# A change to a kernel

A Trainium2 kernel in raw Bass. Each change is traced through the code before it is run; then its result is given, and at the end why.

## The inputs

From the reference program:

~~~python
D_MODEL = 1024
BATCH = 1
SEQ = 256
DEPTH = 2
N_A_LAYERS = DEPTH // 2
N_B_LAYERS = DEPTH - N_A_LAYERS
N_META = 16
EPS = 1e-6
NEG_INF = -1e30
D_FF = 2816
GLA_HEADS = 4
GLA_DK = D_MODEL // 2 // GLA_HEADS
GLA_DV = D_MODEL // GLA_HEADS
GLA_QK = GLA_HEADS * GLA_DK
GLA_V = GLA_HEADS * GLA_DV
GLA_RANK = 16
GLA_TAU = 16.0
GLA_IN = 2 * GLA_QK + 2 * GLA_V + GLA_RANK
CHUNK = 64
N_Q_HEADS = 16
N_KV_HEADS = 4
HEAD_DIM = 64
GROUP = N_Q_HEADS // N_KV_HEADS
WINDOW = 128
ROT_DIM = HEAD_DIM // 4
ROPE_THETA = 500000.0
DEPTH_2 = 1
HG_HEADS = 4
HG_DK = 128
HG_DV = 128
HG_KEY_WIDTH = HG_HEADS * HG_DK
HG_WIDTH = HG_HEADS * HG_DV
HG_CHUNK = 64
MB_HEADS = 8
MB_DH = 64
MB_WIDTH = MB_HEADS * MB_DH
MB_BLOCK = 256
MB_TOPK = 3
MB_QCHUNK = 16
REL_BUCKETS = 32
REL_MAX_DIST = 128
N_GROUPS = 4
EXPERTS_PER_GROUP = 8
N_EXPERTS = N_GROUPS * EXPERTS_PER_GROUP
TOP_K = 2
EXPERT_HIDDEN = 512
MOE_BLOCK = 128
DN_ALPHA = (2.0 * DEPTH_2) ** 0.25
DN_BETA = (8.0 * DEPTH_2) ** -0.25
def setup_inputs(seed=0):
    out = dict(first_inputs(seed))
    for name, value in second_inputs(seed + 1).items():
        if name != "x":
            out[name + "_2"] = value
    return out
def setup_inputs(seed=0):
    import zlib
    import numpy as np
    out = dict(_drawn_inputs(seed))
    spreads = {}
    factors = {'gla_norm': 2.706,
     'kv_norm': 3.182,
     'swa_sinks': 8.0,
     'b_in_2': 8.0,
     'lb_logits_2': 7.995,
     'hg_norm_g_2': 3.565,
     'rel_bias_2': 3.22,
     'b_group_2': 38.335,
     'b_expert_2': 24.197,
     'ln2_b_2': 2.809}
    for name, (base, spread) in spreads.items():
        noise = np.random.default_rng([zlib.crc32(name.encode()), seed]).standard_normal(out[name].shape)
        drawn = base * np.exp(spread * noise) if base else spread * noise
        out[name] = __import__('jax').numpy.asarray(drawn.astype(out[name].dtype))
    for name, factor in factors.items():
        out[name] = (out[name] * factor).astype(out[name].dtype)
    return out
~~~

## The kernel

This version passes the check below. Parts that the changes do not touch are left out, as marked.

~~~python
from contextlib import ExitStack
import numpy as np
import concourse.bass as bass
from concourse import mybir
F32 = mybir.dt.float32
F32R = mybir.dt.float32r
I32 = mybir.dt.int32
U32 = mybir.dt.uint32
ALU = mybir.AluOpType
ACT = mybir.ActivationFunctionType
AX = mybir.AxisListType.X
P = 128
D = 1024
KT = D // P
SEQ = 256
META = 16
TA = SEQ + META
FF = 2816
FT = FF // P
EPS = 1e-6
LN_EPS = 1e-5
GH, GDK, GDV, CH = 4, 128, 256, 64
RANK = 16
NEG = -1e30
ALPHA = float(2.0 ** 0.25)
NE, EH = 32, 512
ARENA = 19008
SLOTS = 64
QUAD = 4 * SLOTS
MAXB = NE + 2 * SEQ // SLOTS
SWA_ROW = P + SEQ + 2 * META
MOBA_ROW = P + SEQ
RAW = 2
PARTS = 4
UNIT = 2 * KT * P
OUT_UNIT = FT * P
# ... lines 37 to 42 stand in the diff
                  ("swa0", P + META), ("swa1", SEQ + META), ("ninf", SEQ), ("onehot", 384)):
    C_COLS[_name] = (sum(n for _, n in C_COLS.values()), _n)
NC_COLS = sum(n for _, n in C_COLS.values())
LEVELS = [64, 32, 16, 8, 4, 2, 1, 0]
P_COLS = {}
for _name, _n in (("gains", 96), ("kv_norm", KT), ("b_gate", GH), ("gla_norm", 2), ("w_lr", KT * RANK),
                  ("w_gate", GH * GDK), ("b_in", 44), ("lb_logits", 8), ("hg_norm", 4), ("ln1_g", KT), ("ln1_b", KT),
                  ("w_route", KT * 36), ("b_route", 36), ("rel_bias", 8), ("sinks", 32)):
    P_COLS[_name] = (sum(n for _, n in P_COLS.values()), _n)
NP_COLS = sum(n for _, n in P_COLS.values())
def constants():
    c = {k: np.zeros((P, n), np.float32) for k, (_, n) in C_COLS.items()}
    i = np.arange(P)
    c["ident"][i, i] = 1
    c["ones"][:] = 1
    d = i % 64
    part = np.where(d < 8, i + 8, i - 8)
    m = i[d < 16]
    c["rot"][part[m], m] = 1
    s, t = i[:, None], i[None, :]
    c["pairmask"][:] = (s // CH == t // CH) & (s <= t)
    c["upper"][:] = s < t
    c["iota"][:] = np.arange(2 * SLOTS)
    col = np.arange(TA)
    c["reset_g"][:] = col % CH != 0
    c["reset_h"][:] = np.arange(SEQ) % P != 0
    inv = np.float32(500000.0) ** (-np.arange(0, 16, 2, dtype=np.float32) / np.float32(16))
    pos = np.where(col < SEQ, col + META, col - SEQ).astype(np.float32)
    ang = pos[None, :] * inv[d % 8][:, None]
    c["cos"][:] = np.where((d < 16)[:, None], np.cos(ang), 1)
    c["sin"][:] = np.where((d < 8)[:, None], -np.sin(ang), np.where((d < 16)[:, None], np.sin(ang), 0))
    own = np.where(t <= s, 0, NEG)
    c["swa0"][:, :P] = own
    c["swa1"][:, :P] = np.where(t > s, 0, NEG)
    c["swa1"][:, P:2 * P] = own
    c["ninf"][:, :] = np.where(np.arange(SEQ)[None, :] <= P + s, 0, NEG)
    dist = 255 - np.arange(384)
    dd = np.maximum(dist, 1).astype(np.float32)
    log_part = 16 + (np.log(dd / np.float32(16)) / np.float32(np.log(8.0)) * np.float32(16)).astype(np.int32)
    bucket = np.where(dist < 16, dist, np.minimum(log_part, 31))
    c["onehot"][:32] = (bucket[None, :] == np.arange(32)[:, None]) & (dist >= 0)[None, :]
    table = np.concatenate([c[k] for k in C_COLS], axis=1)
    levels = np.zeros((P, len(LEVELS), P), np.float32)
    for n, h in enumerate(LEVELS):
        if h:
            levels[:, n] = (s // (2 * h) == t // (2 * h)) & (s % (2 * h) < h) & (t % (2 * h) >= h)
        else:
            levels[:, n] = s == t
# ... lines 91 to 102 left out
    def at(self, i, it=0, body=0):
        b = self.banks[i % len(self.banks)]
        return b, self.base[b] + i // len(self.banks) + it * (body // len(self.banks))
def two_blocks(nc, xT, w_units, w_out_units, w_gate_up, w_down, table, levels, params, rows, out):
    ctx = ExitStack()
    with ctx:
        def sb(name, shape, dt=F32):
            return ctx.enter_context(nc.sbuf_tensor(name, shape, dt))
        def sem(name):
            return ctx.enter_context(nc.semaphore(name))
# ... lines 113 to 130 left out
        with before_moe as early:
            def eb(name, shape, dt=F32):
                return early.enter_context(nc.sbuf_tensor(name, shape, dt))
# ... lines 134 to 140 left out
        late = sb("late", [P, 3 * PIECE])
        m_low = sb("m_low", [P, 2 * D], F32R)
        moe = sb("moe", [P, RAW * OUT_UNIT + 2 * PARTS * HALF + ARENA - 7 * PIECE - 2 * D])
        soon = sb("soon", [P, 4 * PIECE])
        meta_i = sb("meta_i", [1, MAXB + 8], I32)
        ps = [ctx.enter_context(nc.psum_tensor(f"ps{b}", [P, 512], F32)) for b in range(8)]
        ln1_rows = nc.dram_tensor("ln1_rows", [1, 2 * D], F32, kind="Internal").ap()
        bias_rows = nc.dram_tensor("bias_rows", [8, P * 384], F32, kind="Internal").ap()
        def C(name, a=0, b=None, parts=slice(0, P)):
            at, n = C_COLS[name]
            return cst[parts, at + a:at + (n if b is None else b)]
        def W(name, a=0, b=None, parts=slice(0, P)):
            at, n = P_COLS[name]
            return par[parts, at + a:at + (n if b is None else b)]
        def gain(g, m, table=par):
            at = P_COLS["gains"][0] if table is par else 0
            return table[:, at + g * KT + m:at + g * KT + m + 1]
        place = [0]
        def room(n):
# ... lines 160 to 166 left out
        m_lg, m_lb = zg[:, 0:D], zg[:, D:2 * D]
# ... lines 168 to 183 left out
        g_v = room(2 * D)
        g_vm = room(D)
        g_r = zg
        g_b = room(GH * TA)
        g_att = g_b
        g_sq = room(2 * GH * TA)
        g_e1, g_e2 = g_sq[:, 0:GH * TA], g_sq[:, GH * TA:2 * GH * TA]
        g_o = room(KT * TA)
        g_e0, g_k = g_o[:, 0:GH * TA], g_o[:, GH * TA:2 * GH * TA]
        g_kw, g_q = room(GH * TA), room(GH * TA)
        g_kwT = room(GH * 384)
        g_s = room(GH * 4 * GDV)
        g_dec = room(GH * 4)
        g_lr = room(TA)
        place[0] = 0
        s_q = room(KT * SEQ)
        s_t = room(2 * SEQ)
        s_o = room(KT * SEQ)
        a_p = [room(2 * SWA_ROW) for _ in range(3)]
        a_pT = [room(1280) for _ in range(2)]
        place[0] = 0
        b_sga, b_sgb = zg, room(KT * SEQ)
        b_sg = room(4 * SEQ)
        b_p = room(8 * SEQ)
        b_kf, b_q = b_p[:, 0:4 * SEQ], b_p[:, 4 * SEQ:8 * SEQ]
        b_b, b_e, b_qk = (room(4 * SEQ) for _ in range(3))
        b_bo, b_sq = b_b, b_qk
        b_v, b_mv = room(2 * 512), room(2 * 512)
        b_mq, b_mk = room(4 * SEQ), room(4 * SEQ)
        b_bias = room(8 * SEQ)
        b_att = room(3 * 512)
        b_a = room(4 * SEQ)
        b_lv = room(len(LEVELS) * P)
        b_rows = room(2 * 512)
        b_pT = [arena[:, place[0] - 2 * 1024 + i * 768:place[0] - 2 * 1024 + (i + 1) * 768] for i in range(2)]
        b_ps = [b_p[:, 0:2 * MOBA_ROW], b_p[:, 2 * MOBA_ROW:4 * MOBA_ROW], b_att[:, 0:2 * MOBA_ROW]]
        place[0] = 0
        def moe_room(n):
            at = place[0]
            place[0] += n
            assert place[0] <= moe.shape[1], place[0]
            return moe[:, at:at + n]
        at = C_COLS["reset_g"][0]
        m_g, m_b = cst[:, at:at + D], cst[:, at + D:at + 2 * D]
        m_r = par
        r_, at_ = {}, 64
        for name, n in (("lg", 72), ("gl", 8), ("gt", 8), ("g1", 8), ("ge", 8), ("em", 64), ("tmp", 64), ("tmp2", 64), ("o1", 64),
                        ("o2", 64), ("gtop", 2), ("top1", 2), ("top2", 2), ("place", 2), ("ev", 2), ("pg", 2),
                        ("w1", 2), ("w2", 2), ("dest", 4), ("cnt", 32), ("nb", 32), ("end", 32), ("beg", 32),
                        ("eb", MAXB - NE), ("e64", 32), ("cmp", (MAXB - NE) * 32)):
            r_[name] = m_r[:, at_:at_ + n]
            at_ += n
        assert at_ <= NP_COLS, at_
        m_P = x_lo[:, 512:512 + 2 * QUAD]
        m_xT = moe_room(KT * QUAD)
        m_PW = moe_room(8 * P)
        m_t = [moe_room(QUAD) for _ in range(4)] + [kT[:, i, 0:QUAD] for i in range(2)]
        m_zero, m_alpha = moe_room(P), moe_room(P)
# ... lines 242 to 251 stand in the diff
        b_br = arena[:, 2 * FT * TA:2 * FT * TA + 8 * 384]
        consts_in, params_in, x_in, levels_in, rows_in, ln2_in = (
            sem(n) for n in ("consts_in", "params_in", "x_in", "levels_in", "rows_in", "ln2_in"))
        bias_out, bias_in, out_stored = sem("bias_out"), sem("bias_in"), sem("out_stored")
        full = [sem(f"full{b}") for b in range(8)]
# ... lines 257 to 264 stand in the diff
        sq_made, sq_used, std_made = sem("sq_made"), sem("sq_used"), sem("std_made")
        squared, sums_made = sem("squared"), sem("sums_made")
        eps_set, eps_made, turned_back = sem("eps_set"), sem("eps_made"), sem("turned_back")
        xhi_made, scaled = sem("xhi_made"), sem("scaled")
        gate_silu, hid_made = sem("gate_silu"), sem("hid_made")
        x_ready, h_ready = sem("x_ready"), sem("h_ready")
        act_chain, dve_chain = sem("act_chain"), sem("dve_chain")
        soft_made, decay_in, decay_made = (sem(n) for n in ("soft_made", "decay_in", "decay_made"))
        q_roped, neg_max, exp_made, p_ready = (sem(n) for n in ("q_roped", "neg_max", "exp_made", "p_ready"))
        lb_in, lb_exp = sem("lb_in"), sem("lb_exp")
        hg_arg, hg_ln, lvl_in, lvl_exp, lvl_ready = (
            sem(n) for n in ("hg_arg", "hg_ln", "lvl_in", "lvl_exp", "lvl_ready"))
        ln1_out, ln1_in, ln1_cols, stats_made, ln_std, x_scale, x2_gained, x2_ready = (
            sem(n) for n in ("ln1_out", "ln1_in", "ln1_cols", "stats_made", "ln_std", "x_scale", "x2_gained", "x2_ready"))
        route_in, route_exp, m_ready, table_ready = (
            sem(n) for n in ("route_in", "route_exp", "m_ready", "table_ready"))
        rows_lo, g_full, g_made = sem("rows_lo"), sem("g_full"), sem("g_made")
        p_made, pw_made, pw_turned, parts_made, moved = (
            sem(n) for n in ("p_made", "pw_made", "pw_turned", "parts_made", "moved"))
        y_ready, y_zeroed, silu_made, y_done = (sem(n) for n in ("y_ready", "y_zeroed", "silu_made", "y_done"))
        fin_var, fin_std, out_ready = (sem(n) for n in ("fin_var", "fin_std", "out_ready"))
        units, uses = Stream(), [0] * 8
        MAIN = [0, 1, 2, 3]
        G_INDEX = {0: 0, 1: 2, 2: 3, 3: 5}
        plan = {}
        def ffn_plan(n):
            plan[f"in{n}"] = (units.take(FT), Tiles(uses, MAIN, 2 * FT))
            plan[f"out{n}"] = (units.take(KT), Tiles(uses, MAIN, KT))
        def tiles(name, banks, n):
            plan[name] = Tiles(uses, banks, n)
        tiles("stat0", [7], 1)
        tiles("rconst", [6], 1)
        tiles("bias", [4, 5], 8)
        ffn_plan(0)
        tiles("stat1", [7], 1)
        tiles("stat2", [7], 1)
        tiles("lr", [4], 1)
        plan["r"] = (units.take(4), Tiles(uses, MAIN, 8))
        tiles("gate", [4, 5, 6, 7], 4)
        plan["v"] = (units.take(4), Tiles(uses, MAIN, 12))
        plan["k"] = (units.take(2), Tiles(uses, MAIN, 4))
        plan["q"] = (units.take(2), Tiles(uses, MAIN, 4))
        tiles("att", [0, 1, 2, 3], 4)
        tiles("kwT", [4, 5, 6, 7], 4)
        tiles("kv", list(range(8)), 12)
        tiles("o", list(range(8)), 8)
        tiles("gst", MAIN, 4)
        plan["gout"] = (units.take(4), Tiles(uses, MAIN, 8))
# ... lines 313 to 353 left out
        N_UNITS = units.n
# ... lines 355 to 357 left out
        def n_units_of(key):
            first = plan[key][0]
            return min([v[0] for v in plan.values() if isinstance(v, tuple) and v[0] > first] + [N_UNITS]) - first
        keys = [key for key, val in plan.items() if isinstance(val, tuple)]
        in_memory = [key for key in keys if key != "hi"]
        in_memory.insert(in_memory.index("mk") + 1, "hi")
        rows_at, next_row = {}, [0, 0]
        for key in in_memory:
            kind = int(key.startswith("out"))
            rows_at[key] = next_row[kind]
            next_row[kind] += n_units_of(key)
        runs = []
        for key in keys:
            kind, row, first, n = int(key.startswith("out")), rows_at[key], plan[key][0], n_units_of(key)
            last = runs[-1] if runs else None
            if last and last[0] == kind == 0 and last[2] + last[3] == first and last[1] + last[3] == row:
                runs[-1] = (0, last[1], last[2], last[3] + n)
            else:
                runs.append((kind, row, first, n))
        is_out = [False] * N_UNITS
        for kind, _, first, n in runs:
            for u in range(first, first + n):
                is_out[u] = bool(kind)
        def half_size(u):
            return HALF if is_out[u] else UNIT // 2
        def raw_slot(u, a, n):
            return raw[:, (u % RAW) * OUT_UNIT + a:(u % RAW) * OUT_UNIT + a + n]
        def part(w, c, a, n):
            return w[:, (c % PARTS) * HALF + a:(c % PARTS) * HALF + a + n]
        @block.sync
        def _(sp):
            sp.dma_start(h[:, :], xT).then_inc(x_in, 16)
            sp.dma_start(par[:, :], params).then_inc(params_in, 16)
            def load(kind, row, u, it=0):
                n = OUT_UNIT if kind else UNIT
                src = (w_out_units if kind else w_units)[bass.ds(row + RAW * it, 1), :, :]
                if not isinstance(it, int) or u >= RAW:
                    sp.wait_ge(lo_made, 2 * (u - RAW) + 2 + 2 * RAW * it)
                sp.dma_start(raw_slot(u, 0, n), src.rearrange("a p n -> (a p) n")).then_inc(landed[u % RAW], 16)
            last_units = plan["wo"][0]
            for kind, row, first, n in runs:
                head = RAW if first == 0 else 0
                tail = first + n - last_units if first <= last_units < first + n else 0
                for j in range(head):
                    load(kind, row + j, first + j)
                if head:
                    sp.dma_start(cst[:, :], table).then_inc(consts_in, 16)
                row, first, n = row + head, first + head, n - head - tail
                with sp.Fori(0, n // RAW) as it:
                    for j in range(RAW):
                        load(kind, row + j, first + j, it)
# ... lines 409 to 447 stand in the diff
        @block.gpsimd
        def _(pool):
            for i in (6, 7):
                pool.wait_ge(evac[plan["bias"].at(i)[0]], plan["bias"].at(i)[1] + 1)
            for i in range(8):
                pool.dma_start(bias_rows[i, :].rearrange("(p n) -> p n", p=P),
                               b_br[:, i * 384:(i + 1) * 384]).then_inc(bias_out, 16)
            pool.wait_ge(bias_out, 8 * 16)
            for i, name in enumerate(("ln1_g", "ln1_b")):
                at, n = P_COLS[name]
                with nc.allow_non_contiguous_dma(reason="two rows of gains"):
                    pool.dma_start(ln1_rows[0, i * D:(i + 1) * D].rearrange("(m p) -> p m", p=P),
                                   params[:, at:at + n]).then_inc(ln1_out, 16)
            pool.wait_ge(ln1_out, 32)
            for i in range(2):
                with nc.allow_non_contiguous_dma(reason="gains in the order of the gathered tiles"):
                    pool.dma_start(small[:, 272 + 8 * i:280 + 8 * i].rearrange("p (a k) -> p a k", k=4),
                                   ln1_rows[0, i * D:(i + 1) * D].rearrange("(a f k) -> f a k", a=2, k=4)).then_inc(ln1_cols, 16)
            t = plan["stat11"].at(0)
            pool.wait_ge(full[t[0]], t[1] + 1)
            for i in range(8):
                src = bias_rows[i, 127:127 + P * 383].rearrange("(p n) -> p n", p=P)[:, 0:SEQ]
                pool.dma_start(b_bias[:, i * SEQ:(i + 1) * SEQ], src).then_inc(bias_in, 16)
            pool.dma_start(b_lv, levels).then_inc(levels_in, 16)
            pool.dma_start(b_rows, rows[:, 0:1024]).then_inc(rows_in, 16)
            pool.wait_ge(x_ready, 12 * KT)
            pool.dma_start(zg[:, 0:2 * D], ln1_rows.to_broadcast([P, 2 * D])).then_inc(ln1_in, 16)
            t = plan["wo"][1].at(7)
            pool.wait_ge(full[t[0]], t[1] + 1)
            pool.dma_start(m_g, rows[:, 1024:2048]).then_inc(ln2_in, 16)
            pool.dma_start(m_b, rows[:, 2048:3072]).then_inc(ln2_in, 16)
            pool.wait_ge(ln1_in, 16)
            pool.wait_ge(silu_made, 1)
            pool.wait_ge(rows_lo, 4)
            for p in range(2):
                o = m_o[:, p * D:(p + 1) * D]
                nc.gpsimd.tensor_tensor(o, o, m_lg, ALU.mult).then_inc(x2_gained, 1)
                pool.wait_ge(x2_gained, p + 1)
                nc.gpsimd.tensor_tensor(o, o, m_lb, ALU.add).then_inc(x2_ready, 1)
        @block.tensor
        def _(pe):
            def mm(out_ap, lhsT, rhs, start, stop):
                return nc.tensor.matmul(out_ap, lhsT, rhs, start=start, stop=stop, skip_group_check=True)
            def turn(out_ap, in_ap):
                k = in_ap.shape[0]
                return nc.tensor.transpose(out_ap, in_ap, C("ident", 0, k, slice(0, k)))
            def free(t):
                if not isinstance(t[1], int) or t[1] > 0:
# ... lines 496 to 507 left out
            def project_as_made(u, T, i, src, w, x_base):
# ... lines 509 to 511 left out
                for k in range(KT):
                    x = slice(k * TA, k * TA + w)
                    pe.wait_ge(x_ready, x_base + k + 1)
                    for j in range(2):
                        first, m = three(banks[j][:, 0:w], part(w_hi, cs[j], k * P, P), part(w_lo, cs[j], k * P, P),
                                         src[0][:, x], src[1][:, x], k == 0, k == KT - 1)
# ... lines 518 to 521 left out
            def project(u, T, i, src, w, it=0, body=0, kt=KT, n_tiles=2, at=0, x_base=None, between=None, within=None):
                if x_base is not None and n_tiles == 2:
                    project_as_made(u, T, i, src, w, x_base)
                    return
                for j in range(n_tiles):
# ... lines 527 to 530 left out
                    for k in range(kt):
                        a = (j % (n_tiles // 2) * kt + k) * P
                        x = slice((at + k) * TA, (at + k) * TA + w)
                        if x_base is not None and j == 0:
                            pe.wait_ge(x_ready, x_base + k + 1)
                        if within is not None and (j, k) == (n_tiles - 1, kt - 2):
                            within()
                        first, m = three(bank[:, 0:w], part(w_hi, c, a, P), part(w_lo, c, a, P),
                                         src[0][:, x], src[1][:, x], k == 0, k == kt - 1)
# ... lines 540 to 542 left out
                    if j == 0 and between is not None:
                        between()
            def project_tokens(u, T, i, src, spans, between=None):
                for j, (a, n) in enumerate(spans):
                    t = T.at(i + j)
                    bank = free(t)
                    for k in range(KT):
# ... lines 550 to 552 left out
                        first, m = three(bank[0:n, 0:256], src[0][:, x], src[1][:, x],
# ... lines 554 to 558 left out
                    if j == 0 and between is not None:
# ... lines 560 to 565 left out
            def stat_end(n, w):
# ... lines 567 to 569 left out
                for _ in range(6):
# ... lines 571 to 584 left out
            def ffn(n, x_base, w, between=None):
# ... lines 586 to 588 left out
                with pe.Fori(1, FT // RAW) as it:
# ... lines 590 to 668 left out
            for i in range(GH):
# ... lines 670 to 672 left out
                v0, v1 = (g_v[:, t * D + i * GDV:t * D + (i + 1) * GDV] for t in (0, 1))
# ... lines 674 to 680 left out
            for i in range(GH):
                taken(plan["att"].at(i))
                taken(plan["kv"].at(3 * i + 2))
                for half in range(2):
# ... lines 685 to 688 left out
                    mm(bank[:, P:2 * P], g_v[:, D + c0:D + c0 + P], g_att[:, i * TA + P:i * TA + 2 * P], False, False)
# ... lines 690 to 730 left out
            def attend(names, groups, first, pbs, pTs, second, row, q_of, k_of, v_of, segs, turns, done, values=None):
                S, TT, V = (plan[x] for x in names)
                t_at = turned_at(turns)
                def scores(g):
                    done(g)
# ... lines 736 to 745 left out
                def turns_of(g):
                    for i, (rows, cols, parts) in enumerate(turns):
                        t = TT.at(len(turns) * g + i)
                        bank = free(t)
                        for u, s, c in parts:
                            n, b = divmod(u, 2)
# ... lines 752 to 757 left out
                def outputs(g):
                    t = V.at(g)
                    bank = free(t)
                    if g == 0 and values is not None:
# ... lines 762 to 772 left out
                if values is not None:
# ... lines 774 to 805 left out
            def section(name, js=None):
                u0, T = plan[name]
                for j in js if js is not None else range(4 if name in ("ga", "gb") else 2):
# ... lines 809 to 888 left out
                project(u0 + j, T, 2 * j, X, SEQ, x_base=None if j else 88,
                        between=(lambda: tokens_2(2)) if j == 3 else None)
                if 1 <= j < 3:
                    tokens_2(j - 1)
            tokens_2(3)
            pe.wait_ge(y_ready, 1)
            for i in range(4):
                taken(T.at((6, 7, 5)[i]) if i < 3 else t_route)
                m = mm(ps[i][:, :], m_zero, cst[:, 0:512], True, False)
            m.then_inc(y_zeroed, 1)
            for _ in range(4):
                mm(ps[0][:, :], m_zero, cst[:, 0:512], False, False)
            pe.wait_ge(m_ready, 1)
            t = plan["cnt"].at(0)
            bank = free(t)
            M0, M1 = m_r[:, 0:32], m_r[:, 32:64]
            mm(bank[:, 0:32], C("ones"), M0, True, False)
            mm(bank[:, 0:32], C("ones"), M1, False, True).then_inc(full[t[0]], 1)
            t = plan["pos"].at(0)
            bank = free(t)
            mm(bank[:, 0:32], C("upper"), M0, True, True)
            mm(bank[:, 32:64], C("upper"), M1, True, False)
            mm(bank[:, 32:64], C("ones"), M0, False, True)
            for p, left in enumerate(((("upper", M0),), (("upper", M1), ("ones", M0)))):
                at = slice(64 + 32 * p, 96 + 32 * p)
                for i, (name, M) in enumerate(left):
                    mm(bank[:, at], C(name), M, i == 0, False)
                m = mm(bank[:, at], C("iota", SLOTS, SLOTS + 1, slice(0, 1)).to_broadcast([1, P]), C("iota", 0, 32, slice(0, 1)),
                       False, True)
            m.then_inc(full[t[0]], 1)
            for _ in range(3):
                mm(ps[0][:, :], m_zero, cst[:, 0:512], False, False)
            def gather(q, n):
                bank = ps[GATHER[q]]
                if q == 3:
                    pe.wait_ge(g_made, 4 * n + 1)
                for j in range(2):
                    kt = 2 * q + j
                    for p in range(2):
                        for x in (m_xhi, m_xlo):
                            m = mm(bank[:, j * QUAD:(j + 1) * QUAD], x[p][:, kt * P:(kt + 1) * P],
                                   m_P[:, p * QUAD:(p + 1) * QUAD], p == 0 and x is m_xhi, p == 1 and x is m_xlo)
                m.then_inc(g_full, 1)
            def combine(s, ps_of=(0, 1)):
                for p in ps_of:
                    for n in range(2):
                        hs = slice(64 * n, 64 * n + 64)
                        for y in m_y:
# ... lines 937 to 953 stand in the diff
                        for j in range(2):
# ... lines 955 to 961 stand in the diff
                pe.wait_ge(pw_made, b + 1)
                for p in range(2):
                    m = turn(ps[7][:, p * P:(p + 1) * P], m_PW[:, (2 * s + p) * P:(2 * s + p + 1) * P])
                m.then_inc(pw_turned, 1)
                combine(s - 1, (0,))
                pe.wait_ge(evac[5], E_BASE[5] + b + 1)
                for c in range(2):
                    m = turn(ps[6][:, c * P:(c + 1) * P], m_h[:, c * P:(c + 1) * P])
                m.then_inc(full[6], 1)
                combine(s - 1, (1,))
                if s == 3:
                    pe.wait_ge(p_made, quad + 2)
                    gather(0, quad + 1)
                    gather(1, quad + 1)
                pe.wait_ge(ht_made, b + 1)
                if s == 3:
# ... lines 978 to 992 stand in the diff
            for i in (4, 5, 6):
                pe.wait_ge(evac[i], E_BASE[i])
            for q in range(4):
                pe.wait_ge(rows_lo, 2 if q < 2 else 4)
                gather(q, 0)
            pe.wait_ge(y_ready, 2)
            for s in range(4):
                expert(0, s)
                if s >= 2:
                    p = s - 2
                    pe.wait_ge(x2_ready, p + 1)
                    for n in range(2):
                        mm(ps[2 * p + n][:, :], m_alpha, m_o[:, p * D + n * 512:p * D + (n + 1) * 512], False, False)
            pe.wait_ge(count_ready, 1)
            n_quads = pe.value_load(meta_i[0:1, MAXB:MAXB + 1], min_val=NE // 4, max_val=MAXB // 4)
            with pe.Fori(1, n_quads) as quad:
                for s in range(4):
                    expert(quad, s)
            pe.wait_ge(evac[7], E_BASE[7] + 4 * n_quads)
            for p in range(2):
                combine(3, (p,)).then_inc(y_done, 1)
        @block.scalar
        def _(act):
            chain, ahead = [0], [0]
            def did(ins):
                ins.then_inc(act_chain, 1)
                chain[0] += 1
            def own():
                act.wait_ge(act_chain, chain[0])
            def filled(t):
                act.wait_ge(full[t[0]], t[1] + 1)
                return ps[t[0]]
            def split_half(u, j, it=0, filled_since=False):
                n = half_size(u)
                c = 2 * u + j
                act.wait_ge(landed[u % RAW], 16 * (u // RAW + 1) + 16 * it)
                if (not isinstance(it, int) or c >= PARTS) and not filled_since:
                    act.wait_ge(half_begun, c - PARTS + 2 + 2 * RAW * it)
                nc.scalar.activation(part(w_hi, c, 0, n), raw_slot(u, j * n, n), ACT.Copy).then_inc(hi_made, 1)
            def split(u, it=0):
                split_half(u, 0, it)
                split_half(u, 1, it)
            def split_to(u, halves=2):
                while ahead[0] < min(2 * u + halves, 2 * N_UNITS):
                    split_half(ahead[0] // 2, ahead[0] % 2)
                    ahead[0] += 1
            def square(q, src, w):
                if q % 8 >= 2:
                    act.wait_ge(sq_used, 7 * (q // 8) + q % 8 - 1)
                nc.scalar.activation(sq[:, q % 2, 0:w], src, ACT.Square).then_inc(sq_made, 1)
            def high(m, src, w, dst=x_hi, **scale):
                nc.scalar.activation(tile(dst, m, w), src, ACT.Copy, **scale).then_inc(xhi_made, 1)
            def operands(n, w, gain_of, also=None):
                for m in range(KT):
                    if n:
                        act.wait_ge(h_ready, 8 * (n // 2 - 1) + m + 1)
                    if also is not None:
# ... lines 1050 to 1058 left out
                if n:
                    nc.scalar.activation(sq[:, 0, 0:w], var[:, 0:w], ACT.Square,
                                         scale=float((EPS * D / P) ** 0.5)).then_inc(eps_made, 1)
                if also is not None:
                    for m in range(KT):
                        high(m, tile(h, m, w), w, scale=gain_of(m))
            def root(t, src, dst):
                act.wait_ge(evac[t[0]], t[1] + 1)
                nc.scalar.activation(dst, src, ACT.Sqrt).then_inc(std_made, 1)
            def root_stat(n, w, columns=False):
# ... lines 1069 to 1072 left out
                if columns:
                    nc.scalar.activation(small[:, 252:254], bank[:, 300:302], ACT.Sqrt, scale=1.0 / D)
                    nc.scalar.activation(small[0:META, 254:255], bank[0:META, 302:303], ACT.Sqrt, scale=1.0 / D)
                if n % 2 or n == 0:
                    nc.scalar.activation((var if n else std)[:, 0:w], bank[:, 0:w], ACT.Sqrt, bias=small[:, 264:265],
                                         scale=1.0 / D).then_inc(evac[t[0]], 1)
                else:
                    nc.scalar.activation(std[:, 0:w], bank[:, 0:w], ACT.Sqrt, scale=1.0 / D).then_inc(evac[t[0]], 1)
            def branch_out(name, n, g, table, w, per=2):
# ... lines 1082 to 1094 left out
                if u < N_UNITS:
                    split_half(u, 1, filled_since=True)
                    ahead[0] += 1
            def ffn(n, g, w):
# ... lines 1099 to 1106 left out
                with act.Fori(1, FT // 2 - 1) as it:
# ... lines 1108 to 1194 left out
            def attend(names, groups, first, pbs, pTs, second, row, turns, o, sinks, between=None):
                S, TT, V = (plan[x] for x in names)
                def exponents(g):
# ... lines 1198 to 1201 left out
                    for u in range(4):
                        n, b = divmod(u, 2)
# ... lines 1204 to 1212 left out
                if between is not None:
                    between(0)
                for g in range(groups):
                    if g + 1 < groups:
                        exponents(g + 1)
                    if g == 0 and between is not None:
# ... lines 1219 to 1241 left out
            def sect(name, i, dst, func, col):
                t = plan[name][1].at(i)
                split_to(plan[name][0] + i // 2 + 1)
                nc.scalar.activation(dst, filled(t)[:, 0:SEQ], func, bias=b_in(col)).then_inc(evac[t[0]], 1)
# ... lines 1246 to 1257 left out
            for j in range(8):
                for i in range(2):
                    name, m = ("ga", 2 * j + i) if j < 4 else ("gb", 2 * (j - 4) + i)
                    dst = tile(b_sga, m, SEQ) if j < 4 else b_sgb[:, m * SEQ:(m + 1) * SEQ]
                    sect(name, m, dst, ACT.Sigmoid, (28 if j < 4 else 36) + m)
# ... lines 1263 to 1284 left out
            split_to(N_UNITS)
# ... lines 1286 to 1290 left out
            for i in (0, 2, 1, 3):
                t = plan["xtok"].at(i)
                p, c = i // 2, i % 2 * 512
                a = p * D + c
# ... lines 1295 to 1314 left out
            act.wait_ge(count_ready, 1)
            n_quads = act.value_load(meta_i[0:1, MAXB:MAXB + 1], min_val=NE // 4, max_val=MAXB // 4)
            with act.Fori(0, n_quads) as quad:
                for s in range(4):
                    b = 4 * quad + s
# ... lines 1320 to 1325 left out
                    if s == 3:
                        for q in range(4):
                            gathered(q, quad + 1)
# ... lines 1329 to 1333 left out
            for p in range(2):
                act.wait_ge(out_ready, 2 * p + 2)
                act.dma_start(out[0, p * P:(p + 1) * P, 512:D], m_o[:, p * D + 512:(p + 1) * D]).then_inc(out_stored, 16)
            act.wait_ge(out_stored, 64)
        @block.vector
        def _(dve):
# ... lines 1340 to 1345 left out
            def own(c=None):
                dve.wait_ge(dve_chain, chain[0] if c is None else c)
# ... lines 1348 to 1364 left out
            def split_to(u, halves=2):
                while ahead[0] < min(2 * u + halves, 2 * N_UNITS):
                    split_half(ahead[0] // 2, ahead[0] % 2)
                    ahead[0] += 1
            def low_part(dst, src):
                return v.tensor_tensor(dst[1], src, dst[0].bitcast(F32), ALU.subtract)
            def to_x(m, src, w):
                dst = tile(x_hi, m, w), tile(x_lo, m, w)
                then(v.tensor_copy(dst[0], src))
                low_part(dst, src).then_inc(x_ready, 1)
# ... lines 1375 to 1382 left out
            def inverse_root(t, w, mean_of, eps, mid, root, dst):
# ... lines 1384 to 1387 left out
                then(v.reciprocal(dst, root))
# ... lines 1389 to 1398 left out
            def low(m, w, factor=None, dst=(x_hi, x_lo), src=None):
                highs[0] += 1
                dve.wait_ge(xhi_made, highs[0])
                src = tile(h, m, w) if src is None else src
                hi = tile(dst[0], m, w).bitcast(F32)
                if factor is None:
                    e = v.tensor_tensor(tile(dst[1], m, w), src, hi, ALU.subtract)
                else:
                    e = v.scalar_tensor_tensor(tile(dst[1], m, w), src, factor, hi, ALU.mult, ALU.subtract)
# ... lines 1408 to 1422 left out
            def residual(name, n, w, factor_of=None, dst=(x_hi, x_lo), per=2):
# ... lines 1424 to 1439 left out
                for m in range(KT + 2):
# ... lines 1441 to 1450 left out
                    if m >= 2:
                        low(m - 2, w, factor_of and factor_of(m - 2), dst)
                split_to(u0 + (KT - 1) // per + 2)
            def ffn_in(n, w):
                u0, T = plan[f"in{n}"]
                def hidden(j, it):
                    tg, tu = T.at(2 * j, it, 4), T.at(2 * j + 1, it, 4)
                    at = it * (2 * TA) + j * TA
                    cols = slice(at, at + w) if isinstance(it, int) else bass.ds(at, w)
# ... lines 1460 to 1473 left out
                with dve.Fori(1, FT // 2 - 1) as it:
# ... lines 1475 to 1546 left out
            for j in range(4):
                split_to(plan["v"][0] + j + 1)
                for s, n in enumerate((P, P, META)):
                    t = plan["v"][1].at(3 * j + s)
                    dst = g_vm[0:n, j * 256:(j + 1) * 256] if s == 2 else g_v[:, s * D + j * 256:s * D + (j + 1) * 256]
                    v.tensor_scalar(dst, filled(t)[0:n, 0:256], small[0:n, 256 + s:257 + s], None, ALU.mult)\
# ... lines 1553 to 1606 left out
            for i in range(GH):
# ... lines 1608 to 1611 left out
                for half in range(2):
                    o = tile(g_o, 2 * i + half, TA)
                    v.tensor_tensor(o, o, r, ALU.mult).then_inc(scaled, 1)
                    if i or half:
                        low(2 * i + half - 1, TA, src=tile(g_o, 2 * i + half - 1, TA))
            low(7, TA, src=tile(g_o, 7, TA))
# ... lines 1618 to 1668 left out
            def attend(names, groups, first, pbs, second, row, masks_of, sinks, between=None, values=None):
# ... lines 1670 to 1692 left out
                def normalise(g):
# ... lines 1694 to 1699 left out
                    for u in range(4):
                        n, b = divmod(u, 2)
# ... lines 1702 to 1704 left out
                for g in range(2):
                    maxima(g)
                    if values is not None:
                        values(g)
                normalise(0)
                for g in range(groups):
# ... lines 1711 to 1714 left out
                    if between is not None:
# ... lines 1716 to 1783 left out
            def token_rows(name, dst, at, j):
                for p in range(2):
                    t = plan[name][1].at(2 * j + p)
                    v.tensor_tensor(dst[:, p * 512 + j * 256:p * 512 + (j + 1) * 256], filled(t)[:, 0:256],
# ... lines 1788 to 1914 left out
            def rows_low(half):
                for p in range(2):
                    mine(plan["xtok"].at(2 * p + half))
                    c = half * 512
                    a = p * D + c
# ... lines 1920 to 1983 left out
            v.tensor_copy(meta_i[0:1, MAXB:MAXB + 1], r_["place"][0:1, 0:1]).then_inc(count_ready, 1)
# ... lines 1985 to 2010 left out
            dve.wait_ge(count_ready, 1)
            n_quads = dve.value_load(meta_i[0:1, MAXB:MAXB + 1], min_val=NE // 4, max_val=MAXB // 4)
            with dve.Fori(0, n_quads) as quad:
                for s in range(4):
                    b = 4 * quad + s
                    if s == 0:
                        dve.wait_ge(moved, quad + 1)
                        dve.wait_ge(pw_made, b + 4)
                        choose().then_inc(parts_made, 1)
                        dve.wait_ge(parts_made, 2 * quad + 3)
                        dve.wait_ge(g_full, 4 * quad + 4)
# ... lines 2022 to 2029 left out
                    if s == 0:
                        dve.wait_ge(parts_made, 2 * quad + 4)
                        dve.wait_ge(p_made, quad + 2)
# ... lines 2033 to 2050 left out
            for p in range(2):
                for n in range(2):
                    did(v.scalar_tensor_tensor(m_o[:, p * D + n * 512:p * D + (n + 1) * 512], ps[2 * p + n][:, :],
# ... lines 2054 to 2057 left out
                for n in range(2):
                    o = m_o[:, p * D + n * 512:p * D + (n + 1) * 512]
                    v.scalar_tensor_tensor(o, o, small[:, 106 + p:107 + p], m_b[:, n * 512:(n + 1) * 512], ALU.mult, ALU.add)\
                        .then_inc(out_ready, 1)
def kernel(x, meta_tokens, norm_gains, w_ffn_in, w_ffn_out, gla_w_in, gla_w_gate, gla_b_gate, gla_norm, gla_w_out,
# ... lines 2063 to 2077 left out
    def ffn_in(w):
        return by_feature(np.stack([w[:, :FF].reshape(D, FT, P), w[:, FF:].reshape(D, FT, P)], axis=2).reshape(D, 2 * FF))
# ... lines 2080 to 2102 left out
    par = {k: np.zeros((P, n), f) for k, (_, n) in P_COLS.items()}
# ... lines 2104 to 2118 left out
    heads = [t * 8 + half * 4 + i for t in range(2) for i in range(4) for _ in range(2) for half in range(2)]
# ... lines 2120 to 2129 left out
    out = nc.dram_tensor("out", (1, SEQ, D), F32, kind="ExternalOutput").ap()
# ... lines 2131 to 2133 left out
~~~

## The check

Each version is built for the chip and then run in the instruction-level simulator with its race detector on. The run must end, and the outputs must be finite and agree with the reference within bounds. A version can fail by a data race, a semaphore race, a deadlock, NaN or inf, wrong values, a read of memory that it has not written, or a refusal by the build. The simulator fills memory that was never written with NaN and refuses most reads of bytes that still belong to an earlier tile. The race detector takes semaphore waits and drains, with what follows from them, as order. Queue order serves between TensorE's matmuls and transposes, except in the row-tile case below; on another engine it does not order a compute instruction's write after an earlier compute instruction's read, whatever the distance. It also counts as data races, when nothing orders them, two engines on one PSUM bank and 32-partition quadrant, reads included; two matmuls from different row tiles of one tiling mode into one bank and quadrant; and two Pool instructions in which different Q7 cores both read or both write the same 16 partitions, the cores being counted from each operand's start partition. A wait on an engine's compute instruction covers its earlier compute instructions. Most reads of SBUF or PSUM bytes last written under another tensor's name are refused, padding included.

## Change 1, to the kernel above

~~~diff
--- before.py
+++ after.py
@@ -37,6 +37,7 @@
 HALF = OUT_UNIT // 2
 EXP_UNITS = 3
 PIECE = 2 * UNIT
+PIECE_PARTS = 2
 C_COLS = {}
 for _name, _n in (("ident", P), ("ones", P), ("rot", P), ("pairmask", P), ("upper", P), ("iota", 2 * SLOTS),
                   ("reset_g", TA), ("reset_h", SEQ), ("cos", TA), ("sin", TA),
@@ -242,10 +243,9 @@
         m_w = moe_room(4)
         m_xhi, m_xlo = [x_hi[:, 768:768 + D], x_lo[:, 1024:1024 + D]], [m_low[:, 0:D], m_low[:, D:2 * D]]
         m_iota = sq[:, 0, 0:QUAD]
-        piece_ahead = soon[:, 0:PIECE]
-        pieces = {at: (late if early is None else soon)[:, n * PIECE:(n + 1) * PIECE]
-                  for at, early, n in (((0, 1), True, 1), ((0, 2), True, 2), ((1, 0), True, 3),
-                                       ((1, 1), None, 0), ((1, 2), None, 1), ((0, 0), None, 2))}
+        piece_rooms = [soon[:, n * PIECE:(n + 1) * PIECE] for n in range(4)] + [late[:, n * PIECE:(n + 1) * PIECE] for n in range(3)]
+        N_ROOMS = len(piece_rooms)
+        loop_rooms = [(4 * EXP_UNITS + n) % N_ROOMS if n < 2 else n - 1 for n in range(2 * EXP_UNITS)]
         m_h, m_sg, m_hT = vs[:, 0, :], vs[:, 1, :], vs[:, 2, :]
         m_y, m_pT = (x_hi[:, 0:512], x_lo[:, 0:512]), [x_hi[:, 512:512 + 2 * P], x_hi[:, 1792:1792 + 2 * P]]
         m_o = h[:, 0:2 * D]
@@ -257,8 +257,8 @@
         evac = [sem(f"evac{b}") for b in range(8)]
         landed = [sem(f"landed{s}") for s in range(RAW)]
         hi_made, lo_made, hw_made = sem("hi_made"), sem("lo_made"), sem("hw_made")
-        e_landed = [sem(f"e_landed{s}") for s in range(2 * EXP_UNITS)]
-        ahead_landed, count_ready = sem("ahead_landed"), sem("count_ready")
+        e_landed = [[sem(f"e_landed{s}_{g}") for g in range(PIECE_PARTS)] for s in range(2 * EXP_UNITS + 1)]
+        count_ready = sem("count_ready")
         half_begun = sem("half_begun")
         exp_begun = sem("exp_begun")
         ht_made, w_taken, yhi_made = sem("ht_made"), sem("w_taken"), sem("yhi_made")
@@ -409,39 +409,43 @@
                 for j in range(n // RAW * RAW, n):
                     load(kind, row + j, first + j)
                 last_row = row + n
-            def load_piece(e, i, dst, done):
+            def load_piece(e, i, room, begun=None):
                 src = w_gate_up[bass.ds(e, 1), 4 * P * i:4 * P * (i + 1), :] if i < 2 else w_down[bass.ds(e, 1), :, :]
-                sp.dma_start(dst, src.rearrange("a (p k) n -> p (a k n)", k=4)).then_inc(done, 16)
-            def load_expert(e, slot, begun=None, of=range(EXP_UNITS)):
-                for i in of:
+                src = src.rearrange("a (p k) n -> p a k n", k=4)
+                n = 4 // PIECE_PARTS
+                for g in range(PIECE_PARTS):
                     if begun is not None:
-                        sp.wait_ge(exp_begun, begun + i + 2)
-                    load_piece(e, i, pieces[slot, i], e_landed[slot * EXP_UNITS + i])
-            def first_loads(j):
+                        sp.wait_ge(exp_begun, begun + g)
+                    sp.dma_start(piece_rooms[room][:, g * n * D:(g + 1) * n * D].rearrange("p (a k n) -> p a k n", a=1, k=n),
+                                 src[:, :, g * n:(g + 1) * n, :]).then_inc(e_landed[room][g], 16)
+            def load_ahead(piece):
+                load_piece(piece // EXP_UNITS, piece % EXP_UNITS, piece % N_ROOMS)
+            for j in range(N_UNITS - last_units):
+                load(0, last_row + j, last_units + j)
                 if j == 0:
                     sp.wait_ge(x_ready, 11 * KT)
-                    load_piece(0, 0, piece_ahead, ahead_landed)
-                elif j < 3:
-                    load_expert(0, 0, of=(j,))
-                else:
-                    load_expert(1, 1, of=(0,))
-            for j in range(N_UNITS - last_units):
-                load(0, last_row + j, last_units + j)
-                first_loads(j)
+                load_ahead(j)
             sp.wait_ge(lo_made, 2 * N_UNITS)
-            load_expert(1, 1, of=(1,))
+            load_ahead(4)
             t = plan["wo"][1].at(7)
             sp.wait_ge(full[t[0]], t[1] + 1)
-            load_expert(1, 1, of=(2,))
-            load_expert(2, 0, of=(0,))
-            load_expert(2, 0, 0, of=(1, 2))
-            load_expert(3, 1, EXP_UNITS)
+            load_ahead(5)
+            load_ahead(6)
+            for piece in range(7, 6 * EXP_UNITS):
+                e, i = divmod(piece, EXP_UNITS)
+                if e < 4:
+                    load_piece(e, i, piece % N_ROOMS, PIECE_PARTS * (piece - 7) + 2)
+                else:
+                    n = piece % (2 * EXP_UNITS)
+                    load_piece(e, i, loop_rooms[n], PIECE_PARTS * (piece - (7 if e == 4 and n < 2 else 6)) + 2)
             sp.wait_ge(table_ready, 1)
             n_pairs = sp.value_load(meta_i[0:1, MAXB + 1:MAXB + 2], min_val=NE // 2, max_val=MAXB // 2)
-            with sp.Fori(2, n_pairs) as pair:
+            with sp.Fori(3, n_pairs) as pair:
                 for j in range(2):
                     e = sp.value_load(meta_i[0:1, bass.ds(2 * pair + j, 1)], min_val=0, max_val=NE - 1)
-                    load_expert(e, j, 2 * EXP_UNITS * pair + EXP_UNITS * (j - 2))
+                    for i in range(EXP_UNITS):
+                        n = j * EXP_UNITS + i
+                        load_piece(e, i, loop_rooms[n], PIECE_PARTS * 2 * EXP_UNITS * pair + PIECE_PARTS * (n - 6) + 2)
             for p in range(2):
                 sp.wait_ge(out_ready, 2 * p + 1)
                 sp.dma_start(out[0, p * P:(p + 1) * P, 0:512], m_o[:, p * D:p * D + 512]).then_inc(out_stored, 16)
@@ -937,17 +941,21 @@
                             m = mm(ps[2 * p + n][:, :], m_pT[s % 2][hs, p * P:(p + 1) * P], y[hs, :], False, False)
                 return m
             def expert(quad, s):
-                b, r = 4 * quad + s, s % 2
-                use = 32 * quad + 16 * (s // 2) + 16
+                b = 4 * quad + s
+                def arrived(i, g):
+                    piece = EXP_UNITS * s + i
+                    if isinstance(quad, int):
+                        room, use = piece % N_ROOMS, 16 * (piece // N_ROOMS + 1)
+                    else:
+                        room = loop_rooms[piece % (2 * EXP_UNITS)]
+                        use = 32 * quad + 16 * (piece // (2 * EXP_UNITS)) + (16 if 4 * EXP_UNITS - N_ROOMS > room else 0)
+                    pe.wait_ge(e_landed[room][g], use)
+                    return piece_rooms[room]
                 pe.wait_ge(evac[5], E_BASE[5] + b)
                 for i in range(2):
-                    weights = pieces[r, i]
-                    if isinstance(b, int) and b == i == 0:
-                        weights = piece_ahead
-                        pe.wait_ge(ahead_landed, 16)
-                    else:
-                        pe.wait_ge(e_landed[r * EXP_UNITS + i], use - 16 if r == i == 0 else use)
                     for kk in range(4):
+                        if kk % (4 // PIECE_PARTS) == 0:
+                            weights = arrived(i, kk * PIECE_PARTS // 4)
                         k = 4 * i + kk
                         if s == 0 and k in (0, 4, 6):
                             pe.wait_ge(g_made, 4 * quad + max(2, k // 2 + 1))
@@ -955,7 +963,7 @@
                             wt = weights[:, kk * D:(kk + 1) * D].rearrange("p (g f j k) -> p g j f k", g=2, j=2, k=2)[:, :, j]
                             m = mm(ps[5][64 * j:64 * j + 64, :].rearrange("p (g f k) -> p g f k", g=2, k=2),
                                    m_xT[:, k * QUAD + s * 64:k * QUAD + s * 64 + 64], wt, k == 0, k == KT - 1)
-                            if kk == 0 and j == 0:
+                            if kk % (4 // PIECE_PARTS) == 0 and j == 0:
                                 m.then_inc(exp_begun, 1)
                 m.then_inc(full[5], 1)
                 pe.wait_ge(evac[7], E_BASE[7] + b)
@@ -978,15 +986,16 @@
                     gather(2, quad + 1)
                     gather(3, quad + 1)
                 pe.wait_ge(w_taken, b + 1)
-                pe.wait_ge(e_landed[r * EXP_UNITS + 2], use)
                 for i in range(2):
+                    if 2 * i % (4 // PIECE_PARTS) == 0:
+                        weights = arrived(2, 2 * i * PIECE_PARTS // 4)
                     for kk in range(2):
                         k = 2 * i + kk
                         for n in range(2):
                             a = k * D + n * 512
                             m = mm(ps[7][64 * n:64 * n + 64, :], m_hT[:, kk * P + 64 * i:kk * P + 64 * i + 64],
-                                   pieces[r, 2][:, a:a + 512], k == 0, k == 3)
-                            if k == 0 and n == 0:
+                                   weights[:, a:a + 512], k == 0, k == 3)
+                            if k % (4 // PIECE_PARTS) == 0 and n == 0:
                                 m.then_inc(exp_begun, 1)
                 m.then_inc(full[7], 1)
             pe.wait_ge(p_made, 1)
~~~

### Trace

1. Hunks in order.
   - A constant `PIECE_PARTS = 2` is added.
   - `pieces` and `piece_ahead` become `piece_rooms`, seven views of `soon` (rooms 0-3) and `late` (rooms 4-6), with `loop_rooms`.
   - `e_landed` becomes 7 x 2 semaphores, and `ahead_landed` goes.
   - On sync, each piece loads as two half DMAs. Pieces 0-17 load with static expert numbers, and the dynamic loop starts at pair 3.
   - In `expert`, `arrived(i, g)` chooses room and wait value, and `exp_begun` rises at the start of each half.
   - The down projection does the same for piece 2 of an expert.

2. Rooms. `UNIT` is 2·8·128 = 2048, so `PIECE` is 4096 = 4·D. Seven rooms fill `soon` (4·PIECE) and `late` (3·PIECE) exactly, with no new storage. `loop_rooms`: n = 0, 1 give (12+n) % 7 = 5, 6; n = 2..5 give 1, 2, 3, 4. The list is [5, 6, 1, 2, 3, 4], six distinct rooms, and room 0 is retired after piece 7.

3. Are rooms filled before their bytes are free of earlier tensors? In the old code `piece_ahead` was soon 0, (0,1) soon 1, (0,2) soon 2, (1,0) soon 3, (1,1) late 0, (1,2) late 1, and expert 2's first piece late 2. The new pieces 0-6 go to rooms 0-6, the same places. The guards match too: `x_ready, 11 * KT` precedes piece 0; `lo_made, 2 * N_UNITS` precedes piece 4; the `wo` full wait precedes 5 and 6. The old `first_loads` would load (1,0) again for every j above 3, and the old expert 1 needs it once, so the unit loop has four trips. `load_ahead(j)` therefore covers pieces 0-3, and no piece is skipped or moved earlier.

4. DMA shape. The source is `"a (p k) n -> p a k n"` with k = 4: 512 rows give [128, 1, 4, 1024], cut to [128, 1, 2, 1024] by `g * n:(g + 1) * n`. The destination is 2·1024 columns viewed as [128, 1, 2, 1024]. Shapes agree. Partitions come from dim 0 and the last dim is contiguous. `w_down` has 512 rows, so it fits the same form. Half g holds k = 2g and 2g+1, at columns 2g·D onward, which is where the old whole load put them.

5. `exp_begun` arithmetic. Gate pieces increment at kk = 0 and 2 with j = 0; the down piece at k = 0 and 2 with n = 0. Each piece gives two increments, so the start of half g of piece q brings the count to 2q + g + 1. Half g is finished with once the next half's first matmul has completed, at 2q + g + 2. The Trainium skill's TensorE page says matmuls complete in program order, so that increment covers all earlier readers of the half.

6. Waits of the static reloads. `load_piece` waits for `begun + g`.
   - Piece 7 goes to room 0, formerly piece 0: 2·0 + 2 = 2, then 3. Required 2 and 3.
   - Piece 11 goes to room 4, formerly piece 4: 10, 11. Required 10, 11.
   - Piece 12 (e = 4, n = 0) goes to room 5, formerly piece 5: 2·(12−7)+2 = 12. Required 12. Piece 13 goes to room 6, formerly piece 6: 14, as required.
   - Piece 14 (n = 2) goes to room 1, last holding piece 8: 2·(14−6)+2 = 18. Required 18.
   - Piece 17 goes to room 4, last holding piece 11: 24, 25. Required 24, 25.
   The one irregular pair is exactly the branch `e == 4 and n < 2`.

7. Dynamic loop. Pair 3, n = 0 is piece 18 in room 5, last holding piece 12. The wait is 12·3 + 2·(0−6) + 2 = 26, and 2·12 + 2 = 26. Pair 10, n = 5 is piece 65, last holding piece 59: 120 − 2 + 2 = 120 = 2·59 + 2. The pattern holds to the last pair.

8. `arrived` values. For quad 0, piece 6 is room 6 with 16; piece 7 is room 0 with 32; piece 11 is room 4 with 32. The loads give these totals. For quad 1, piece 0 (global 12) is room 5: pieces 5 and 12 make 32, and the code gives 32 + 0 + 0. Global 14 is room 1: pieces 1, 8, 14 make 48, and the code gives 32 + 16, since 12 − 7 = 5 > 1. Global 18 in room 5 should be 48: 32 + 16. Quad 2, room 5 should be 64: 64. Room 4 satisfies 5 > 4 and rooms 5 and 6 do not, matching which rooms got a second load within the first twelve pieces. The selected half is also right: kk·2//4 gives 0 and 1 for kk = 0, 2, and 2·i·2//4 gives i for the down projection.

9. Can another increment meet one of these waits? Two DMAs in flight on one semaphore would be unsafe for a wait that counts only the first of them, as the Trainium skill's DMA page warns. Here each room half has its own semaphore, and its next DMA is issued only after `exp_begun` passes the current reader, whose queue had already met its landing wait. No two are in flight together. The same chain orders write after read and write after write.

10. Can sync stall itself? `table_ready` is now awaited after piece 17, which needs count 25, the first matmul of piece 12 in quad 1. Piece 12 was issued earlier and needs count 13 for its second half, the first matmul of piece 6, loaded ahead. Every reload waits for the start of a piece whose load was already issued. Quad 1 needs `count_ready`, produced on vector, and no printed line makes that wait on sync's `table_ready`.

11. Are experts 4 and 5 truly blocks 4 and 5? The lines filling `meta_i` are left out. The position matmuls add iota column 64 times iota 0..31, so expert e starts at slot 64e; `eb` has only `MAXB - NE` entries for the extra blocks. Blocks 0-31 are thus experts 0-31, and static numbers 4 and 5 agree. `n_pairs` is at least 16, so starting at 3 skips only what is already loaded.

12. Remaining names. `weights` is bound at kk = 0 before use, and rebound at the down piece's i = 0. `quad` is the int 0 in the first calls and symbolic in the loop, so `isinstance` picks correctly. Semaphores grow from 7 to 14 here; those named in print total roughly 110 of the 256 on the core, of which some are reserved.

13. The riskiest new access is the half reload into rooms 5 and 6 at pieces 12 and 13, where the room distance changes from seven to six; `PIECE_PARTS * (piece - (7 if e == 4 and n < 2 else 6)) + 2` closes it. No fault remains in the printed lines, so a pass is expected.

Verdict before the run: it passes the check (chance of passing: 92 in 100).

### Result

The version passed the check. It also gave the right result on a Trainium2 chip.

## Why change 1 passed

A near version deadlocked:

~~~text
DeadlockException: Deadlock detected!
simulate(): machine quiescent with 8 timeline(s) still parked — deadlock:
  Core 0: SP waits for PE, PE waits for SP.
  The program has branches, so an instruction said to be still to come may never run.
  Core 0: SP is stuck at I-475 (DMACopy, kernel.py:419): exp_begun (Sem146) is 24 and must be >= 25. PE I-8250 (Matmult, kernel.py:494) would add 1, but comes 1 instruction after I-8248, where PE is stuck; 23 more instructions would add to it.
[cut]
~~~

From that version to this one:

~~~diff
--- before.py
+++ after.py
@@ -948,5 +948,6 @@
                         room, use = piece % N_ROOMS, 16 * (piece // N_ROOMS + 1)
                     else:
-                        room, use = loop_rooms[piece % 6], 32 * quad + 16 * (s // 2) + 16
+                        room = loop_rooms[piece % (2 * EXP_UNITS)]
+                        use = 32 * quad + 16 * (piece // (2 * EXP_UNITS)) + (16 if 4 * EXP_UNITS - N_ROOMS > room else 0)
                     pe.wait_ge(e_landed[room][g], use)
                     return piece_rooms[room]
~~~

The place most easily broken is the landing count PE waits for in the first loop trip. Seven rooms serve the first twelve pieces, then six rooms are used, so rooms 5 and 6 hold one static piece in quad 0 while rooms 1 to 4 hold two. Piece 12 is only the second load of room 5, so its semaphore reaches 32. Piece 14 is the third load of room 1, so 48. The passing line is `(16 if 4 * EXP_UNITS - N_ROOMS > room else 0)`: 5 > room adds 16 for rooms 1 to 4 and nothing for 5 and 6.

The near version computed `32 * quad + 16 * (s // 2) + 16`, which is 48 for piece 12. The third load of room 5 is piece 18, issued by SP after piece 17. The second half of piece 17 waits for 2·(17−6)+2+1 = 25, and the 25th increment is piece 12's first matmul. That matches the message: `exp_begun` is 24 and must be 25, and PE is stuck just ahead of the matmul that would add 1. The message does not name PE's own wait; likely it is the one on `e_landed[5][0]`. The rule, from the code and the message: a wait may not count a load queued behind what the waiter must release.

The trace in hindsight. The forecast was right. Step 8 decided it, giving 32 for piece 12 in room 5, 48 for piece 14 in room 1 and 48 for piece 18, all confirmed by recount. Step 6's 24 and 25 for piece 17 match the near version's message. Step 3 inferred four unit-loop trips without seeing the `wo` plan, and steps 10 and 11 leaned on left-out lines for `table_ready` and the expert table; the pass settles these for the simulator and the stated chip result for the chip run.

To carry over. When a ring of buffers changes its number of rooms part way, count per room how many loads have landed at the first use after the change, and check that the consumer's wait never includes a load queued behind a release that the consumer makes only after that wait.
